# Tail of the odd layer: order of the last output adds, turn-backs, final norm and row stores

A Trainium2 kernel in raw Bass, reviewed for correctness before it was run.

## The reference

~~~python
import math
import jax, jax.numpy as jnp
from jax import lax
import numpy as np
D_MODEL = 1024
BATCH = 1
SEQ = 512
DEPTH = 2
EXPAND = 2
D_INNER = EXPAND * D_MODEL
HEAD_DIM = 64
ROPE_THETA = 500000.0
ROPE_DIM = HEAD_DIM // 4
BLOCK = 128
EPS = 1e-6
DA_WIDTH = D_INNER // 2
DA_VDIM = 2 * HEAD_DIM
DA_HEADS = DA_WIDTH // DA_VDIM
HG_WIDTH = D_INNER - DA_WIDTH
HG_EXPAND = 128
HG_HEADS = HG_WIDTH // HG_EXPAND
HG_CHUNK = 64
SW_HEADS = D_INNER // HEAD_DIM
SW_KV_HEADS = SW_HEADS // 8
SW_WINDOW = 128
N_EVEN = (DEPTH + 1) // 2
N_ODD = DEPTH // 2
EVEN_SIZES = (DA_WIDTH, DA_WIDTH, DA_WIDTH, DA_WIDTH,
              HG_WIDTH, HG_WIDTH, HG_WIDTH, HG_WIDTH, HG_WIDTH)
ODD_SIZES = (D_INNER, SW_KV_HEADS * HEAD_DIM, SW_KV_HEADS * HEAD_DIM, D_INNER)
EVEN_IN = sum(EVEN_SIZES)
ODD_IN = sum(ODD_SIZES)
kernel_name = "hybrid_diffattn_hgrn2_swa_encoder"
def rmsnorm(x, w):
    xf = x.astype(jnp.float32)
    y = xf * lax.rsqrt(jnp.mean(xf * xf, axis=-1, keepdims=True) + EPS)
    return (y * w.astype(jnp.float32)).astype(x.dtype)
def split_cols(t, sizes):
    idx = [int(v) for v in np.cumsum(sizes)[:-1]]
    return jnp.split(t, idx, axis=-1)
def rope_tables(seq):
    inv = ROPE_THETA ** (-jnp.arange(0, ROPE_DIM, 2, dtype=jnp.float32) / ROPE_DIM)
    ang = jnp.arange(seq, dtype=jnp.float32)[:, None] * inv[None, :]
    return jnp.cos(ang), jnp.sin(ang)
def partial_rope(x, cos, sin):
    c = cos[None, :, None, :].astype(x.dtype)
    s = sin[None, :, None, :].astype(x.dtype)
    x1 = x[..., :ROPE_DIM // 2]
    x2 = x[..., ROPE_DIM // 2:ROPE_DIM]
    return jnp.concatenate([x1 * c - x2 * s, x2 * c + x1 * s, x[..., ROPE_DIM:]], axis=-1)
def differential_attention(q, k, v, lam_p, lam_init, subln_w, cos, sin):
    B, S, _ = q.shape
    H = DA_HEADS
    n = S // BLOCK
    q = partial_rope(q.reshape(B, S, 2 * H, HEAD_DIM), cos, sin).reshape(B, S, H, 2, HEAD_DIM)
    k = partial_rope(k.reshape(B, S, 2 * H, HEAD_DIM), cos, sin).reshape(B, S, H, 2, HEAD_DIM)
    v = v.reshape(B, S, H, DA_VDIM)
    lp = lam_p.astype(jnp.float32)
    lam = jnp.exp(jnp.sum(lp[0] * lp[1])) - jnp.exp(jnp.sum(lp[2] * lp[3])) + lam_init
    scale = HEAD_DIM ** -0.5
    qb = q.reshape(B, n, BLOCK, H, 2, HEAD_DIM).transpose(1, 0, 2, 3, 4, 5)
    def one_block(qx):
        s = jnp.einsum('bqhcd,bkhcd->bhcqk', qx, k, preferred_element_type=jnp.float32) * scale
        p = jax.nn.softmax(s, axis=-1)
        a = p[:, :, 0] - lam * p[:, :, 1]
        return jnp.einsum('bhqk,bkhv->bqhv', a.astype(v.dtype), v)
    o = lax.map(one_block, qb).transpose(1, 0, 2, 3, 4).reshape(B, S, H, DA_VDIM)
    o = rmsnorm(o, subln_w) * (1.0 - lam_init)
    return o.reshape(B, S, DA_WIDTH)
def hgrn2_chunk_scan(q, log_f, k, v):
    B, S, H, dk = q.shape
    dv = v.shape[-1]
    C = HG_CHUNK
    n = S // C
    def to_chunks(t):
        return t.reshape(B, n, C, H, t.shape[-1]).transpose(1, 0, 3, 2, 4)
    qc, gc, kc, vc = to_chunks(q), to_chunks(log_f), to_chunks(k), to_chunks(v)
    G = jnp.cumsum(gc, axis=3)
    tril = jnp.tril(jnp.ones((C, C), dtype=bool))[None, None, :, :, None]
    def step(state, xs):
        qb, Gb, kb, vb = xs
        diff = Gb[:, :, :, None, :] - Gb[:, :, None, :, :]
        decay = jnp.exp(jnp.where(tril, diff, -jnp.inf))
        A = jnp.einsum('bhtd,bhsd,bhtsd->bhts', qb, kb, decay)
        o = jnp.einsum('bhts,bhsv->bhtv', A, vb)
        o = o + jnp.einsum('bhtd,bhdv->bhtv', qb * jnp.exp(Gb), state)
        g_last = Gb[:, :, -1]
        k_dec = kb * jnp.exp(g_last[:, :, None, :] - Gb)
        new_state = jnp.exp(g_last)[..., None] * state + jnp.einsum('bhsd,bhsv->bhdv', k_dec, vb)
        return new_state, o
    s0 = jnp.zeros((B, H, dk, dv), jnp.float32)
    _, o = lax.scan(step, s0, (qc, G, kc, vc))
    return o.transpose(1, 0, 3, 2, 4).reshape(B, S, H, dv)
def hgrn2_bidirectional(q, f_fwd, f_bwd, i, lb, norm_w):
    B, S, _ = q.shape
    shp = (B, S, HG_HEADS, HG_EXPAND)
    qf = jax.nn.silu(q.astype(jnp.float32)).reshape(shp)
    vf = i.astype(jnp.float32).reshape(shp)
    def gates(z, lb_d):
        z = z.astype(jnp.float32).reshape(shp)
        lb_d = lb_d.reshape(HG_HEADS, HG_EXPAND)
        log_f = jnp.logaddexp(jnp.log(lb_d), jnp.log1p(-lb_d) + jax.nn.log_sigmoid(z))
        key = (1.0 - lb_d) * jax.nn.sigmoid(-z)
        return log_f, key
    lf_f, k_f = gates(f_fwd, lb[0])
    o_f = hgrn2_chunk_scan(qf, lf_f, k_f, vf)
    lf_b, k_b = gates(f_bwd, lb[1])
    rev = lambda t: jnp.flip(t, axis=1)
    o_b = rev(hgrn2_chunk_scan(rev(qf), rev(lf_b), rev(k_b), rev(vf)))
    o = rmsnorm(o_f + o_b, norm_w)
    return o.reshape(B, S, HG_WIDTH).astype(q.dtype)
def window_gqa_with_sink(q, k, v, sink, cos, sin):
    B, S, _ = q.shape
    Hkv = SW_KV_HEADS
    G = SW_HEADS // Hkv
    n = S // BLOCK
    q = partial_rope(q.reshape(B, S, SW_HEADS, HEAD_DIM), cos, sin)
    k = partial_rope(k.reshape(B, S, Hkv, HEAD_DIM), cos, sin)
    v = v.reshape(B, S, Hkv, HEAD_DIM)
    def banded(t):
        tp = jnp.pad(t, ((0, 0), (BLOCK, BLOCK), (0, 0), (0, 0))).reshape(B, n + 2, BLOCK, Hkv, HEAD_DIM)
        band = jnp.concatenate([tp[:, :-2], tp[:, 1:-1], tp[:, 2:]], axis=2)
        return band.transpose(1, 0, 2, 3, 4)
    qb = q.reshape(B, n, BLOCK, Hkv, G, HEAD_DIM).transpose(1, 0, 2, 3, 4, 5)
    kb, vb = banded(k), banded(v)
    sink_g = sink.astype(jnp.float32).reshape(Hkv, G)[None, :, :, None, None]
    q_idx = jnp.arange(BLOCK)[:, None]
    k_off = jnp.arange(3 * BLOCK)[None, :] - BLOCK
    in_window = jnp.abs(k_off - q_idx) <= SW_WINDOW
    scale = HEAD_DIM ** -0.5
    def one_block(args):
        blk, qx, kx, vx = args
        s = jnp.einsum('bqhgd,bkhd->bhgqk', qx, kx, preferred_element_type=jnp.float32) * scale
        key_pos = blk * BLOCK + k_off
        valid = in_window & (key_pos >= 0) & (key_pos < S)
        s = jnp.where(valid, s, -jnp.inf)
        m = jnp.maximum(jnp.max(s, axis=-1, keepdims=True), sink_g)
        p = jnp.exp(s - m)
        p = p / (jnp.sum(p, axis=-1, keepdims=True) + jnp.exp(sink_g - m))
        return jnp.einsum('bhgqk,bkhd->bqhgd', p.astype(vx.dtype), vx)
    o = lax.map(one_block, (jnp.arange(n), qb, kb, vb))
    return o.transpose(1, 0, 2, 3, 4, 5).reshape(B, S, SW_HEADS * HEAD_DIM)
def even_layer(x, norm_w, w_in, w_out, lam_p, lam_init, subln_w, hg_norm_w, lb, cos, sin):
    h = rmsnorm(x, norm_w)
    proj = jnp.einsum('bsd,de->bse', h, w_in)
    qa, ka, va, ga, qh, ffw, fbw, ih, gh = split_cols(proj, EVEN_SIZES)
    oa = differential_attention(qa, ka, va, lam_p, lam_init, subln_w, cos, sin) * jax.nn.silu(ga)
    ob = hgrn2_bidirectional(qh, ffw, fbw, ih, lb, hg_norm_w) * jax.nn.silu(gh)
    return jnp.einsum('bse,ed->bsd', jnp.concatenate([oa, ob], axis=-1), w_out)
def odd_layer(x, norm_w, w_in, w_out, sink, cos, sin):
    h = rmsnorm(x, norm_w)
    proj = jnp.einsum('bsd,de->bse', h, w_in)
    qc, kc, vc, gc = split_cols(proj, ODD_SIZES)
    oc = window_gqa_with_sink(qc, kc, vc, sink, cos, sin) * jax.nn.silu(gc)
    return jnp.einsum('bse,ed->bsd', oc, w_out)
def setup_inputs(seed: int = 0) -> dict:
    key = jax.random.key(seed)
    ks = jax.random.split(key, 16)
    f32 = jnp.float32
    nrm = lambda k, shp, sc: jax.random.normal(k, shp, f32) * sc
    return {
        "x": nrm(ks[0], (BATCH, SEQ, D_MODEL), 1.0),
        "norm_even": 1.0 + nrm(ks[1], (N_EVEN, D_MODEL), 0.02),
        "w_in_even": nrm(ks[2], (N_EVEN, D_MODEL, EVEN_IN), D_MODEL ** -0.5),
        "lambda_qk": nrm(ks[3], (N_EVEN, 4, HEAD_DIM), 0.1),
        "subln_w": 1.0 + nrm(ks[4], (N_EVEN, DA_VDIM), 0.02),
        "hgrn_norm_w": 1.0 + nrm(ks[5], (N_EVEN, HG_EXPAND), 0.02),
        "hgrn_lb_logits": nrm(ks[6], (2, N_EVEN, HG_WIDTH), 0.5),
        "w_out_even": nrm(ks[7], (N_EVEN, D_INNER, D_MODEL), D_INNER ** -0.5),
        "norm_odd": 1.0 + nrm(ks[8], (N_ODD, D_MODEL), 0.02),
        "w_in_odd": nrm(ks[9], (N_ODD, D_MODEL, ODD_IN), D_MODEL ** -0.5),
        "sink_logits": nrm(ks[10], (N_ODD, SW_HEADS), 0.5),
        "w_out_odd": nrm(ks[11], (N_ODD, D_INNER, D_MODEL), D_INNER ** -0.5),
        "final_norm": 1.0 + nrm(ks[12], (D_MODEL,), 0.02),
    }
def reference(x, norm_even, w_in_even, lambda_qk, subln_w, hgrn_norm_w, hgrn_lb_logits,
              w_out_even, norm_odd, w_in_odd, sink_logits, w_out_odd, final_norm):
    S = x.shape[1]
    cos, sin = rope_tables(S)
    lb_cum = jnp.cumsum(jax.nn.softmax(hgrn_lb_logits.astype(jnp.float32), axis=1), axis=1)
    lb_all = lb_cum - lb_cum[:, :1]
    for layer in range(DEPTH):
        j = layer // 2
        if layer % 2 == 0:
            lam_init = 0.8 - 0.6 * math.exp(-0.3 * layer)
            x = x + even_layer(x, norm_even[j], w_in_even[j], w_out_even[j], lambda_qk[j],
                               lam_init, subln_w[j], hgrn_norm_w[j], lb_all[:, j], cos, sin)
        else:
            x = x + odd_layer(x, norm_odd[j], w_in_odd[j], w_out_odd[j], sink_logits[j], cos, sin)
    return rmsnorm(x, final_norm)
_drawn_inputs = setup_inputs
def setup_inputs(seed=0):
    import zlib
    import numpy as np
    out = dict(_drawn_inputs(seed))
    spreads = {}
    factors = {'norm_even': 3.165,
     'lambda_qk': 8.0,
     'subln_w': 8.0,
     'hgrn_norm_w': 6.455,
     'norm_odd': 8.0,
     'sink_logits': 8.0,
     'final_norm': 2.893}
    for name, (base, spread) in spreads.items():
        noise = np.random.default_rng([zlib.crc32(name.encode()), seed]).standard_normal(out[name].shape)
        drawn = base * np.exp(spread * noise) if base else spread * noise
        out[name] = __import__('jax').numpy.asarray(drawn.astype(out[name].dtype))
    for name, factor in factors.items():
        out[name] = (out[name] * factor).astype(out[name].dtype)
    return out
~~~

## The kernel before

This version passed the check below.

Parts that the change does not touch are left out, as marked.

~~~python
from contextlib import ExitStack
import numpy as np
import concourse.bass as bass
from concourse import mybir
ALU = mybir.AluOpType
ACT = mybir.ActivationFunctionType
AX_X = mybir.AxisListType.X
F32 = mybir.dt.float32
F32R = mybir.dt.float32r
BF16 = mybir.dt.bfloat16
U8 = mybir.dt.uint8
P = 128
SEQ = 512
DM = 1024
KT = DM // P
DI = 2 * DM
HD = 64
ROPE = HD // 4
NC = SEQ // P
HEADS = 8
PAIRS = 16
LEVELS = 7
ORDER = (6, 5, 0, 1, 2, 3, 4)
LP = P + 1
WARM = 9
ODD_FIRST = (DI, DI + 2 * P, 0)
SCALE = HD ** -0.5
LAM_INIT = 0.8 - 0.6 * 1.0
EPS = 1e-6
MASKED = -1e30
EXP_LOG = "natural_log_exp_and_others"
DMA = 16
SWAP = list(range(ROPE // 2, ROPE)) + list(range(ROPE // 2)) + list(range(ROPE, 32))
# ... lines 34 to 42 left out
class Bank:
    def __init__(self, nc, ctx, name, per=0, lead=0, tensor=None):
        self.t = ctx.enter_context(nc.psum_tensor(f"bank_{name}", [P, SEQ], F32)) if tensor is None else tensor
        self.full = Count(ctx.enter_context(nc.semaphore(f"{name}_full")), per, lead)
        self.free = Count(ctx.enter_context(nc.semaphore(f"{name}_free")), per, lead)
# ... lines 48 to 53 left out
class Root:
    def __init__(self, nc, ctx, name, xT, ones, eps, squares, rstd):
        sem = lambda s: Count(ctx.enter_context(nc.semaphore(f"{name}_{s}")))
# ... lines 57 to 80 left out
class Unscaled:
    def __init__(self, nc, ctx, name, xT, w, hH, hL):
        sem = lambda s: Count(ctx.enter_context(nc.semaphore(f"{name}_{s}")))
        self.high, self.low = map(sem, ("high", "low"))
        self.xT, self.w, self.hH, self.hL = xT, w, hH, hL
    def split_high(self, act, k, of=None):
        of = self.xT[:, k] if of is None else of
        act.activation(self.hH[:, k], of, ACT.Copy, scale=self.w[:, k:k + 1]).then_inc(self.high.sem, 1)
    def split_low(self, dve, k, of=None):
        of = self.xT[:, k] if of is None else of
        dve.wait_ge(self.high.sem, self.high.at(0, k + 1))
        dve.scalar_tensor_tensor(out=self.hL[:, k], in0=of, scalar=self.w[:, k:k + 1],
                                 in1=self.hH[:, k].bitcast(F32), op0=ALU.mult,
                                 op1=ALU.subtract).then_inc(self.low.sem, 1)
class Handover:
    def __init__(self, nc, ctx, xT, wn, ones, eps, rstd):
        self.hH = ctx.enter_context(nc.sbuf_tensor("hH", [P, KT, SEQ], F32R))
        self.hL = ctx.enter_context(nc.sbuf_tensor("hL", [P, KT, SEQ], F32R))
        tensors = [ctx.enter_context(nc.psum_tensor(f"bank_proj{b}", [P, SEQ], F32)) for b in range(2)]
        self.tensors = tensors
        self.PB = [Bank(nc, ctx, "odd_proj0", 6, 2, tensors[0]), Bank(nc, ctx, "odd_proj1", 2, 3, tensors[1])]
        self.raw = Unscaled(nc, ctx, "unscaled", xT, wn[:, 1], self.hH, self.hL)
        self.rms = Root(nc, ctx, "rms_next", xT, ones, eps, None, rstd)
        self.w_landed = [Count(ctx.enter_context(nc.semaphore(f"odd_weights{i}_landed")), 1,
                               (1, 1, 2, 1)[i], DMA) for i in range(4)]
        self.rope_landed = Count(ctx.enter_context(nc.semaphore("rope_again_landed")), unit=DMA)
        self.third_high, self.third_low = (Count(ctx.enter_context(nc.semaphore(f"third_weights_{part}")))
# ... lines 108 to 114 left out
def even_layer(nc, w_raw, w_hi, w_lo, wn, rstd, xT, eye, ones, rope, eps, x, w_in, w_out, norm, lam, subln, hgw,
               rope_d, levels_d, eye_d, w_in_next, norm_next, over):
    with ExitStack() as ctx:
        sb = lambda name, shape, dt=F32: ctx.enter_context(nc.sbuf_tensor(name, shape, dt))
        sem = lambda name, *a, **k: Count(ctx.enter_context(nc.semaphore(name)), *a, **k)
# ... lines 120 to 160 left out
        PB = [Bank(nc, ctx, f"proj{b}", 3, 1, (*over.tensors, None)[b]) for b in range(3)]
        S = [Bank(nc, ctx, "score0", 10, 0), Bank(nc, ctx, "score1", 10, 0)]
        O, W = Bank(nc, ctx, "out", 6, -4), Bank(nc, ctx, "wide", 4, -3)
        T = Bank(nc, ctx, "turn", 8, 0)
        XB = [S[0], S[1], T, O, W, PB[2], S[0], S[1]]
        KEPT = (1, 2, 5, 3, 4)
# ... lines 167 to 206 left out
        SECTION = {1: 5, 2: 6, 3: 7, 4: 4, 5: 8, 6: 3, 7: 0, 8: 1, 9: 2}
# ... lines 208 to 228 left out
        LATE = {4: (PB[0], 3), 5: (PB[1], 3), 6: (PB[2], 3), 7: (W, 3)}
        LAST = {0: (S[0], 1), 1: (S[1], 1), 2: (PB[2], 4), 3: (T, 1), 4: (W, 0), 5: (O, 0), 6: (S[0], 2), 7: (S[1], 2)}
# ... lines 231 to 909 left out
        def _(dve):
# ... lines 911 to 940 left out
            def last_lambda():
# ... lines 942 to 944 left out
                dve.wait_ge(lam_steps.sem, lam_steps.at(0, 4))
                dve.tensor_scalar(lam_t, lam_t, LAM_INIT, None, ALU.add).then_inc(lam_steps.sem, 1)
                dve.wait_ge(lam_steps.sem, lam_steps.at(0, 5))
                dve.wait_ge(ready.sem, ready.at(0, 6))
# ... lines 949 to 1018 left out
            def rotate(h, n):
# ... lines 1020 to 1034 left out
                if n == 7:
                    dve.tensor_scalar(parts[:, 0], turned[:, 0], SCALE, None, ALU.mult).then_inc(roped.sem, 1)
                    dve.wait_ge(roped.sem, roped.at(h, i + 4))
                    dve.scalar_tensor_tensor(out=parts[:, 1], in0=turned[:, 0], scalar=SCALE,
# ... lines 1039 to 1338 left out
def odd_layer(nc, w_raw, w_hi, w_lo, rstd, xT, eye, rope, eps, w_in, w_out, norm_out, sink_d, band_d, out, over):
    with ExitStack() as ctx:
        sb = lambda name, shape, dt=F32: ctx.enter_context(nc.sbuf_tensor(name, shape, dt))
        sem = lambda name, *a, **k: Count(ctx.enter_context(nc.semaphore(name)), *a, **k)
        SLOTS = 4
# ... lines 1344 to 1363 left out
        sink, neg_sink = sb("sink", [P, 2 * PAIRS]), sb("neg_sink", [P, 2 * PAIRS])
        row_squares, row_rstd = sb("row_squares", [P, NC, 2]), sb("row_rstd", [P, NC])
        band = sb("band", [P, 3 * P])
        lowest = sb("lowest", [P, 2, 2])
        w_final = soft[:, :, :].rearrange("p a t -> p (a t)")
        rows = [w[:, :, :].rearrange("p k c -> p (k c)") for w in w_raw]
        swapped = vt[:].rearrange("p (t q) -> p t q", q=P)
        neg_max = small[:, 16:32]
        row_sum, weight = small[:, 32:48], small[:, 48:64]
        PB = over.PB
        S = [Bank(nc, ctx, f"odd_score{a}", 8) for a in range(2)]
        T = [Bank(nc, ctx, f"odd_turn{a}", 8, a) for a in range(2)]
        O, W = Bank(nc, ctx, "odd_out", 4), Bank(nc, ctx, "odd_wide", 6, -5)
# ... lines 1377 to 1398 left out
        pair_high, pair_low = sem("pair_y_high"), sem("pair_y_low")
        row_turned, row_squared, row_rooted = ([sem(f"pair{p}_rows_{what}") for p in range(2)]
                                               for what in ("turned", "squared", "rooted"))
        row_weighted = sem("rows_weighted")
        kept_vector, kept_scalar = sem("rows_kept_vector"), sem("rows_kept_scalar")
        final_landed, stores = sem("final_norm_landed", unit=DMA), sem("stored", unit=DMA)
        ROWS = {(0, 0): (S[0], 10), (1, 0): (S[1], 10), (0, 1): (W, 10), (1, 1): (O, 5),
                (2, 0): (T[0], 10), (3, 0): (PB[0], 7), (2, 1): (T[1], 10), (3, 1): (PB[1], 4)}
        ADDED = {(0, 0): ((O, 4), (S[0], 9)), (0, 1): ((S[1], 9), (W, 9)),
                 (1, 0): ((PB[0], 6), (T[0], 9)), (1, 1): ((T[1], 9), (PB[1], 3))}
        TWO = {(0, 0): (O, 4), (0, 2): (S[0], 9), (0, 4): (S[1], 9), (0, 6): (W, 9),
# ... lines 1410 to 1437 left out
        def _(sp):
# ... lines 1439 to 1464 left out
                    for i in range(2):
                        sp.dma_start(qs[HD * i:HD * i + HD, half, c, :].bitcast(F32),
                                     parts[HD * c:HD * c + HD, i, :].bitcast(F32)).then_inc(q_moved.sem, DMA)
            def move_k(g, roped_to):
                sp.wait_ge(roped.sem, roped.at(0, roped_to))
                for c in range(2):
                    to = ks[:, (2 * g + c) * 2 * SEQ:(2 * g + c + 1) * 2 * SEQ].rearrange("p (i t) -> p i t", i=2)
                    for i in range(2):
                        sp.dma_start(to[HD * i:HD * i + HD].bitcast(F32),
                                     parts[HD * c:HD * c + HD, :, :].bitcast(F32)).then_inc(k_moved.sem, DMA)
            load(0, 1)
            sp.dma_start(sink[:], sink_d.broadcast_to([P, 2 * PAIRS])).then_inc(landed.sem, DMA)
            sp.dma_start(band[:], band_d).then_inc(landed.sem, DMA)
            move_k(0, -10)
            move_q(0, 0, -5)
            load(0, 2)
            load(0, 3)
            move_k(1, 0)
            def iteration(h, zeroth, last):
                for n in (4,) if zeroth else (3, 4):
                    if last:
                        load_last(n - 3)
                    else:
                        load(h, n)
                if S[1].full.due(h, 0):
                    sp.wait_ge(S[1].full.sem, S[1].full.at(h, 0))
                sp.sem_inc(load_go.sem, 1)
                move_q(h, 1, 5)
                if not last:
                    load(h, 5)
                    load(h, 6)
                    load_out(h, 0)
                    load_out(h, 1)
                    sp.wait_ge(S[1].full.sem, S[1].full.at(h, tile_use(0, 3)))
                    sp.sem_inc(load_go.sem, 1)
                    move_q(h, 0, 10)
            iteration(0, True, False)
            with sp.Fori(1, HEADS - 1) as h:
                iteration(h, False, False)
            iteration(HEADS - 1, False, True)
            sp.dma_start(w_final, norm_out.broadcast_to([P, DM])).then_inc(final_landed.sem, DMA)
            for t, scalar_n, vector_n in ((0, 0, 2), (1, 1, 3)):
                if scalar_n:
                    sp.wait_ge(kept_scalar.sem, kept_scalar.at(0, scalar_n))
                sp.wait_ge(kept_vector.sem, kept_vector.at(0, vector_n))
                sp.dma_start(out[t * P:(t + 1) * P, :], rows[t]).then_inc(stores.sem, DMA)
            for t, i, kept, n in ((2, 0, kept_scalar, 2), (2, 1, kept_vector, 4), (3, 1, kept_vector, 5)):
                sp.wait_ge(kept.sem, kept.at(0, n))
                sp.dma_start(out[t * P:(t + 1) * P, i * SEQ:(i + 1) * SEQ],
                             rows[t][:, i * SEQ:(i + 1) * SEQ]).then_inc(stores.sem, DMA)
            sp.wait_ge(stores.sem, stores.at(0, 6))
        @block.tensor
        def _(pe):
            def proj(h, n, first=0, end=KT):
                bank, use = bank_of(h, n)
                if first == 0:
                    if n == -3:
                        pe.wait_ge(over.third_low.sem, over.third_low.at(0, 1))
                    else:
                        pe.wait_ge(w_low.sem, w_low.at(h, n))
                    if bank.free.due(h, use - 1):
                        pe.wait_ge(bank.free.sem, bank.free.at(h, use - 1))
                s = slot(n)
                for k in range(first, end):
                    mm = split_product(pe, bank[:], w_hi[s][:, k], w_lo[s][:, k], hH[:, k], hL[:, k],
                                       k == 0, k == KT - 1)
                if end == KT:
                    mm.then_inc(bank.full.sem, through(h, n))
            def scores(h, half, t):
                lo, n = window(t)
                if t == 0:
                    pe.wait_ge(q_moved.sem, q_moved.at(h, 4 * half))
                for a in range(2):
                    if S[a].free.due(h, tile_use(half, t) - 1):
                        pe.wait_ge(S[a].free.sem, S[a].free.at(h, tile_use(half, t) - 1))
                    at, query = S[a][:, 0:n * P], qs[:, half, a, t * P:(t + 1) * P]
                    for part in range(2):
                        keys = ks[:, bass.ds((2 * key_head(h, half) + part) * SEQ + lo * P, n * P)]
                        mm = pe.matmul(at, query, keys, start=part == 0, stop=part == 1)
                    mm.then_inc(S[a].full.sem, 1)
            def turns(h, half, t):
                _, n = window(t)
                for a in range(2):
                    use = tile_use(half, t)
                    pe.wait_ge(softened[a].sem, softened[a].at(h, tile_use(half, t)))
                    if T[a].free.due(h, use - 1):
                        pe.wait_ge(T[a].free.sem, T[a].free.at(h, use - 1))
                    for j in range(n):
                        mm = pe.transpose(T[a][:, j * P:(j + 1) * P], probs[:, t % 2, a, j * P:(j + 1) * P], eye[:])
                    mm.then_inc(T[a].full.sem, 1)
            def values(h, half, t, group):
                lo, n = window(t)
# ... lines 1557 to 1678 left out
            def open_two(p, j, halves=(0, 1)):
# ... lines 1680 to 1682 left out
                for i in halves:
                    split_product(pe, bank[:, pair(i)], w_hi[slot(3)][:, j + i], w_lo[slot(3)][:, j + i],
                                  parts[:, 0, pair(p)], parts[:, 1, pair(p)], i == 0, False)
            def close_two(p, j):
                bank, use = TWO[p, j]
                pe.wait_ge(pair_low.sem, pair_low.at(0, p + 1))
# ... lines 1689 to 1709 left out
            def turn_pair_weight(p):
# ... lines 1711 to 1715 left out
                mm.then_inc(W.full.sem, 1)
            def turn_back(t, i):
                bank, use = ROWS[t, i]
                pe.wait_ge(bank.free.sem, bank.free.at(HEADS - 1, use - 1))
# ... lines 1720 to 1724 left out
            first_head()
            with pe.Fori(1, HEADS // 2) as h:
                iteration(h, 0, 0)
            iteration(HEADS // 2, 1, 0)
            with pe.Fori(HEADS // 2 + 1, HEADS - 1) as h:
                iteration(h, 1, 1)
            iteration(HEADS - 1, 1, 1, last=True)
            turns(HEADS - 1, 0, 3)
            scores(HEADS - 1, 1, 0)
            late_tile(4, W, 4)
            late_tile(5, PB[0], 4)
            values(HEADS - 1, 0, 3, 1)
            turns(HEADS - 1, 1, 0)
            scores(HEADS - 1, 1, 1)
            turn_weight(HEADS - 1, 0, 5)
            late_tile(6, PB[0], 5)
            values(HEADS - 1, 1, 0, 1)
            turns(HEADS - 1, 1, 1)
            scores(HEADS - 1, 1, 2)
            late_tile(7, W, 6)
            values(HEADS - 1, 1, 1, 1)
            add_first_part(6, PB[0])
            add_first_part(7, W)
            turns(HEADS - 1, 1, 2)
            scores(HEADS - 1, 1, 3)
            open_two(1, 0)
            turn_pair_weight(0)
            open_two(0, 2, (0,))
            last_values(2)
            turns(HEADS - 1, 1, 3)
            open_two(0, 2, (1,))
            open_two(0, 4)
            last_values(3)
            open_two(0, 0)
            turn_pair_weight(1)
            close_two(0, 0)
            close_two(0, 2)
            close_two(0, 4)
            close_two(0, 6)
            open_two(1, 2)
            open_two(1, 4)
            turn_back(0, 0)
            turn_back(1, 0)
            close_two(1, 0)
            close_two(1, 2)
            turn_back(0, 1)
            turn_back(1, 1)
            close_two(1, 4)
            turn_back(2, 0)
            turn_back(3, 0)
            close_two(1, 6)
            turn_back(2, 1)
            turn_back(3, 1)
        @block.scalar
        def _(act):
            def high(h, n):
                s = slot(n)
                act.wait_ge(w_in_sem[s].sem, w_in_sem[s].at(h, (n + 2) // SLOTS))
                if n != 1:
                    bank, use = bank_of(h, n - (SLOTS if n > 1 else 3))
                    act.wait_ge(bank.full.sem, bank.full.at(h, use))
                act.activation(w_hi[s][:], w_raw[s][:], ACT.Copy).then_inc(w_high.sem, 1)
            def high_out(h, m):
                act.wait_ge(o_in[m].sem, o_in[m].at(h, 1))
                act.wait_ge(W.full.sem, W.full.at(h, 6))
                act.activation(o_hi[:, m], o_raw[:, m], ACT.Copy).then_inc(o_high.sem, 1)
            def soft_max(h, half, t):
                _, n = window(t)
                for a in range(2):
                    i = 8 * half + 2 * t + a
                    at = probs[:, t % 2, a, 0:n * P]
                    act.wait_ge(S[a].free.sem, S[a].free.at(h, tile_use(half, t)))
                    act.activation(at, at, ACT.Exp, bias=neg_max[:, i:i + 1], scale=-1.0,
                                   accum_out=row_sum[:, i:i + 1]).then_inc(softened[a].sem, 1)
            def high_turn(h, half, t):
                _, n = window(t)
                for a in range(2):
                    act.wait_ge(T[a].full.sem, T[a].full.at(h, tile_use(half, t)))
                    act.activation(probsT[:, 0, 0:n, a], chunked(T[a][:, 0:n * P]),
                                   ACT.Copy).then_inc(probs_high[a].sem, 1)
            def spread_weight(h, half):
                act.wait_ge(weighed.sem, weighed.at(h, 2 * half + 2))
                act.activation(spread[:], weight[:, 8 * half:8 * half + 8].unsqueeze(2).broadcast_to([P, 2 * NC, HD]),
                               ACT.Copy).then_inc(spread_out.sem, 1)
            def swap_halves(h, half, i):
                act.wait_ge(O.full.sem, O.full.at(h, 2 * half + i + 1))
                by_head = O[:].rearrange("p (t a q) -> p t a q", t=2, a=2)
                act.activation(swapped[0:HD, 0:2], by_head[HD:P, :, 0], ACT.Copy).then_inc(swap.sem, 1)
                act.activation(swapped[HD:P, 0:2], by_head[0:HD, :, 1], ACT.Copy).then_inc(swap.sem, 1)
            def high_y(h, half):
                act.wait_ge(scaled_y.sem, scaled_y.at(h, half + 1))
                act.wait_ge(W.full.sem, W.full.at(h, 6))
# ... lines 1817 to 1905 left out
            def high_pair(p):
                act.wait_ge(W.free.sem, W.free.at(HEADS - 1, 7 + p))
                act.wait_ge(W.full.sem, W.full.at(HEADS - 1, 6))
                act.activation(y[:, 1, 0, pair(p)], gated[:, 1, pair(p)], ACT.Copy).then_inc(pair_high.sem, 1)
            def square_rows(p, ats):
                for n, (t, i) in ats:
                    act.wait_ge(row_turned[p].sem, row_turned[p].at(0, n))
                    act.activation(ks[:, (2 * t + i) * SEQ:(2 * t + i + 1) * SEQ], ROWS[t, i][0][:], ACT.Square,
                                   accum_out=row_squares[:, t, i:i + 1]).then_inc(row_squared[p].sem, 1)
            def root_rows(p):
                at = row_rstd[:, 2 * p:2 * p + 2]
                act.wait_ge(row_rooted[p].sem, row_rooted[p].at(0, 1))
                act.activation(at, at, ACT.Ln, bias=eps, scale=1.0 / DM).then_inc(row_rooted[p].sem, 1)
                act.wait_ge(row_rooted[p].sem, row_rooted[p].at(0, 2))
                act.activation(at, at, ACT.Exp, scale=-0.5).then_inc(row_rooted[p].sem, 1)
            def scale_weighted(t, i, n):
                at = rows[t][:, i * SEQ:(i + 1) * SEQ]
                act.wait_ge(row_rooted[t // 2].sem, row_rooted[t // 2].at(0, 3))
                act.wait_ge(row_weighted.sem, row_weighted.at(0, n))
                act.activation(at, at, ACT.Copy, scale=row_rstd[:, t:t + 1]).then_inc(kept_scalar.sem, 1)
            iteration(0, True, False)
            with act.Fori(1, HEADS - 1) as h:
                iteration(h, False, False)
            iteration(HEADS - 1, False, True)
            silu(HEADS - 1, 2, 1)
            act.preload_act_table_set(EXP_LOG)
            high_turn(HEADS - 1, 0, 3)
            soft_max(HEADS - 1, 1, 0)
            spread_weight(HEADS - 1, 0)
            swap_halves(HEADS - 1, 0, 1)
            high_turn(HEADS - 1, 1, 0)
            soft_max(HEADS - 1, 1, 1)
            exp_pair_sink(0)
            high_first_y()
            high_turn(HEADS - 1, 1, 1)
            soft_max(HEADS - 1, 1, 2)
            swap_halves(HEADS - 1, 1, 0)
            high_turn(HEADS - 1, 1, 2)
            spread_pair(0)
            soft_max(HEADS - 1, 1, 3)
            high_turn(HEADS - 1, 1, 3)
            exp_pair_sink(1)
            high_pair(0)
            spread_pair(1)
            swap_last()
            high_pair(1)
            square_rows(0, ((1, (0, 0)), (2, (1, 0)), (3, (0, 1)), (4, (1, 1))))
            root_rows(0)
            square_rows(1, ((1, (2, 0)), (2, (3, 0))))
            scale_weighted(1, 1, 4)
            square_rows(1, ((3, (2, 1)), (4, (3, 1))))
            root_rows(1)
            scale_weighted(2, 0, 5)
            scale_weighted(3, 0, 6)
            act.wait_ge(kept_scalar.sem, kept_scalar.at(0, 3))
            act.dma_start(out[3 * P:4 * P, 0:SEQ], rows[3][:, 0:SEQ]).then_inc(stores.sem, DMA)
        @block.vector
        def _(dve):
            def scale_rope():
                dve.wait_ge(over.rope_landed.sem, over.rope_landed.at(0, 1))
                for i in range(2):
                    dve.tensor_tensor(rope[:, i], rope[:, i], rstd[:], ALU.mult).then_inc(rope_scaled.sem, 1)
                dve.wait_ge(rope_scaled.sem, rope_scaled.at(0, 2))
            def take_values(g):
                dve.wait_ge(PB[1].full.sem, PB[1].full.at(0, g - 2))
                if v_turned.due(0, g):
                    dve.wait_ge(v_turned.sem, v_turned.at(0, g))
                dve.tensor_tensor(vt[:], PB[1][:], rstd[:], ALU.mult).then_inc(PB[1].free.sem, 1)
            def scale_gate(h, n, half, weight_use=None):
                bank, use = bank_of(h, n)
                dve.wait_ge(bank.full.sem, bank.full.at(h, use))
                if weight_use is not None:
                    dve.wait_ge(W.free.sem, W.free.at(h, weight_use))
                dve.tensor_tensor(gate[:, half], bank[:], rstd[:], ALU.mult).then_inc(bank.free.sem, through(h, n))
            ROTATED = {-5: -15, -3: -10, -1: -5, 0: 0, 1: 0, 3: 5}
            def rotate(h, n):
                bank, use = bank_of(h, n)
                i = ROTATED[n]
                dve.wait_ge(bank.full.sem, bank.full.at(h, use))
                if roped.due(h, i):
                    dve.wait_ge(roped.sem, roped.at(h, i))
                dve.tensor_tensor(turned[:, 0], bank[:], rope[:, 0], ALU.mult).then_inc(roped.sem, 1)
                dve.stream_shuffle(turned[:, 1], bank[:], SWAP).then_inc(bank.free.sem, through(h, n))
                dve.wait_ge(bank.free.sem, bank.free.at(h, use))
                dve.tensor_tensor(turned[:, 1], turned[:, 1], rope[:, 1], ALU.mult).then_inc(roped.sem, 1)
                dve.wait_ge(roped.sem, roped.at(h, i + 2))
                dve.tensor_tensor(turned[:, 0], turned[:, 0], turned[:, 1], ALU.add).then_inc(roped.sem, 1)
            def part(h, n):
                i = ROTATED[n]
                dve.wait_ge(roped.sem, roped.at(h, i + 3))
                if n in (-3, 0):
                    dve.wait_ge(k_moved.sem, k_moved.at(0, 4 if n else 8))
                elif n == -1:
                    dve.wait_ge(q_moved.sem, q_moved.at(0, 0))
                elif n > 0:
                    dve.wait_ge(q_moved.sem, q_moved.at(h, 4 * (n // 2)))
# ... lines 2002 to 2089 left out
            dve.wait_ge(landed.sem, landed.at(0, 2))
            dve.tensor_scalar(neg_sink[:], sink[:], -1.0, None, ALU.mult).then_inc(ready.sem, 1)
            dve.wait_ge(ready.sem, ready.at(0, 1))
            rotate(0, -3)
# ... lines 2094 to 2212 left out
            def weigh_pair(p):
                at = slice(8 + 4 * p, 12 + 4 * p)
                dve.wait_ge(pair_exp.sem, pair_exp.at(0, p + 1))
                for a in range(2):
                    dve.wait_ge(softened[a].sem, softened[a].at(HEADS - 1, tile_use(1, 2 * p + 1)))
                dve.tensor_tensor(weight[:, at], weight[:, at], row_sum[:, at], ALU.add).then_inc(pair_weighed.sem, 1)
                dve.wait_ge(pair_weighed.sem, pair_weighed.at(0, 2 * p + 1))
                dve.reciprocal(weight[:, at], weight[:, at]).then_inc(pair_weighed.sem, 1)
            def gate_pair(p):
                dve.wait_ge(PB[1].free.sem, PB[1].free.at(HEADS - 1, 1))
                dve.wait_ge(added.sem, added.at(HEADS - 1, 2 + p + 1))
                if p:
                    dve.wait_ge(PB[1].free.sem, PB[1].free.at(HEADS - 1, 2))
                else:
                    dve.wait_ge(O.free.sem, O.free.at(HEADS - 1, 3))
                dve.tensor_tensor(gated[:, 1, pair(p)], gate[:, 1, pair(p)], summed[:, pair(p)],
                                  ALU.mult).then_inc(pair_gated.sem, 1)
            def weight_pair(p):
                dve.wait_ge(W.full.sem, W.full.at(HEADS - 1, 7 + p))
                dve.wait_ge(pair_gated.sem, pair_gated.at(0, p + 1))
                dve.tensor_tensor(gated[:, 1, pair(p)], gated[:, 1, pair(p)], W[:, pair(p)],
                                  ALU.mult).then_inc(W.free.sem, 1)
            def low_pair(p):
                dve.wait_ge(pair_high.sem, pair_high.at(0, p + 1))
                dve.tensor_tensor(y[:, 1, 1, pair(p)], gated[:, 1, pair(p)], y[:, 1, 0, pair(p)].bitcast(F32),
                                  ALU.subtract).then_inc(pair_low.sem, 1)
            def add_two(p, j):
                bank, use = TWO[p, j]
                dve.wait_ge(bank.full.sem, bank.full.at(HEADS - 1, use))
                dve.tensor_tensor(xT[:, j:j + 2, pair(p)], xT[:, j:j + 2, pair(p)], chunked(bank[:], 2 * P),
                                  ALU.add).then_inc(bank.free.sem, 1)
            def sum_rows(p):
                at = slice(2 * p, 2 * p + 2)
                dve.wait_ge(row_squared[p].sem, row_squared[p].at(0, 4))
                dve.tensor_tensor(row_rstd[:, at], row_squares[:, at, 0], row_squares[:, at, 1],
                                  ALU.add).then_inc(row_rooted[p].sem, 1)
            def weight_rows(t, i, n):
                cols = slice(i * SEQ, (i + 1) * SEQ)
                dve.wait_ge(row_squared[t // 2].sem, row_squared[t // 2].at(0, n))
                dve.tensor_tensor(rows[t][:, cols], ROWS[t, i][0][:], w_final[:, cols],
                                  ALU.mult).then_inc(row_weighted.sem, 1)
            def scale_weighted(t, i, n):
                at = rows[t][:, i * SEQ:(i + 1) * SEQ]
                dve.wait_ge(row_rooted[0].sem, row_rooted[0].at(0, 3))
                dve.wait_ge(row_weighted.sem, row_weighted.at(0, n))
                dve.tensor_scalar(at, at, row_rstd[:, t:t + 1], None, ALU.mult).then_inc(kept_vector.sem, 1)
            def keep_rows(t, i):
                cols = slice(i * SEQ, (i + 1) * SEQ)
                dve.wait_ge(row_rooted[t // 2].sem, row_rooted[t // 2].at(0, 3))
                dve.scalar_tensor_tensor(out=rows[t][:, cols], in0=ROWS[t, i][0][:], scalar=row_rstd[:, t:t + 1],
                                         in1=w_final[:, cols], op0=ALU.mult, op1=ALU.mult).then_inc(kept_vector.sem, 1)
            iteration(0, True, False)
            with dve.Fori(1, HEADS - 1) as h:
                iteration(h, False, False)
            iteration(HEADS - 1, False, True)
            maxima(HEADS - 1, 1, 0)
            weigh(HEADS - 1, 0)
            low_turn(HEADS - 1, 0, 3)
            add_late(4, W, 4)
            add_late(5, PB[0], 4)
            add_halves(HEADS - 1, 0, 1)
            low_turn(HEADS - 1, 1, 0)
            maxima(HEADS - 1, 1, 1)
            shift_pair_sink(0)
            apply_weight(HEADS - 1, 0, 5)
            scale_y(HEADS - 1, 0, HEADS - 1, 5)
            low_first_y()
            low_turn(HEADS - 1, 1, 1)
            maxima(HEADS - 1, 1, 2)
            weigh_pair(0)
            add_late(6, PB[0], 5)
            add_late(7, W, 6)
            maxima(HEADS - 1, 1, 3)
            shift_pair_sink(1)
            low_turn(HEADS - 1, 1, 2)
            add_halves(HEADS - 1, 1, 0)
            gate_pair(0)
            low_turn(HEADS - 1, 1, 3)
            weight_pair(0)
            weigh_pair(1)
            low_pair(0)
            add_last_halves()
            gate_pair(1)
            weight_pair(1)
            add_two(0, 0)
            low_pair(1)
            add_two(0, 2)
            add_two(0, 4)
            add_two(0, 6)
            add_two(1, 0)
            dve.wait_ge(final_landed.sem, final_landed.at(0, 1))
            weight_rows(0, 0, 1)
            add_two(1, 2)
            weight_rows(1, 0, 2)
            weight_rows(0, 1, 3)
            sum_rows(0)
            add_two(1, 4)
            weight_rows(1, 1, 4)
            add_two(1, 6)
            weight_rows(2, 0, 1)
            weight_rows(3, 0, 2)
            scale_weighted(0, 0, 1)
            scale_weighted(0, 1, 3)
            sum_rows(1)
            scale_weighted(1, 0, 2)
            keep_rows(2, 1)
            keep_rows(3, 1)
def hybrid_encoder(nc, x, norm_even, w_in_even, lambda_qk, subln_w, hgrn_norm_w, w_out_even, norm_odd, w_in_odd,
                   sink_logits, w_out_odd, final_norm, rope_d, levels_d, eye_d, band_d, out):
    with ExitStack() as ctx:
        sb = lambda name, shape, dt=F32: ctx.enter_context(nc.sbuf_tensor(name, shape, dt))
        xT = sb("xT", [P, KT, SEQ])
        eye, ones, eps = sb("eye", [P, P]), sb("ones", [P, P]), sb("eps", [P, 1])
        rope = sb("rope", [P, 2, SEQ])
        rstd, wn = sb("rstd", [P, SEQ]), sb("wn", [P, 2, KT])
        w_raw = [sb(f"w_raw{i}", [P, KT, P]) for i in range(3)]
        w_hi, w_lo = ([sb(f"w_{part}{i}", [P, KT, P], F32R) for i in range(3)] for part in ("hi", "lo"))
        over = Handover(nc, ctx, xT, wn, ones[:], eps[:], rstd[:])
        even_layer(nc, w_raw, w_hi, w_lo, wn, rstd, xT, eye, ones[:], rope, eps[:], x, w_in_even,
                   w_out_even, norm_even, lambda_qk, subln_w,
                   hgrn_norm_w, rope_d, levels_d, eye_d, w_in_odd, norm_odd, over)
        odd_layer(nc, w_raw, w_hi, w_lo, rstd, xT, eye, rope, eps[:], w_in_odd, w_out_odd, final_norm, sink_logits,
                  band_d, out, over)
def constants():
    f32 = np.float32
    inv = f32(500000.0) ** (-np.arange(0, ROPE, 2, dtype=f32) / f32(ROPE))
    ang = np.arange(SEQ, dtype=f32)[None, :] * inv[:, None].astype(f32)
    cos, sin = np.cos(ang).astype(f32), np.sin(ang).astype(f32)
    rope = np.zeros((P, 2, SEQ), f32)
    rope[:, 0] = 1.0
    n = ROPE // 2
    for base in (0, HD):
        rope[base:base + n, 0] = rope[base + n:base + 2 * n, 0] = cos
        rope[base:base + n, 1] = -sin
        rope[base + n:base + 2 * n, 1] = sin
    i = np.arange(P)
    levels = np.stack([(i[:, None] >> l + 1 == i[None, :] >> l + 1) & (i[:, None] >> l != i[None, :] >> l)
                       for l in range(LEVELS)], 1).astype(f32)
    q, k = i[:, None], i[None, :]
    band = np.concatenate([np.where(k >= q, 0.0, MASKED), 0.0 * (q + k), np.where(k <= q, 0.0, MASKED)], 1).astype(f32)
    return {"rope": rope, "levels": levels, "eye": np.eye(P, dtype=f32), "band": band}
def kernel(x, norm_even, w_in_even, lambda_qk, subln_w, hgrn_norm_w, hgrn_lb_logits, w_out_even, norm_odd, w_in_odd,
           sink_logits, w_out_odd, final_norm):
    import concourse.bacc as bacc
    from concourse.bass_utils import run_bass_kernel_spmd as run
    x, w_in_even, w_out_even = np.asarray(x), np.asarray(w_in_even), np.asarray(w_out_even)
# ... lines 2359 to 2371 left out
    for name, a in arrays.items():
        feeds[f"in_{name}"] = a = np.ascontiguousarray(a)
        args.append(nc.dram_tensor(f"in_{name}", a.shape, mybir.dt.from_np(a.dtype), kind="ExternalInput").ap())
    args.append(nc.dram_tensor("out", (SEQ, DM), F32, kind="ExternalOutput").ap())
# ... lines 2376 to 2378 left out
~~~

## The change

The tail is made uniform over the four row tiles. The left 512 columns of each tile are weighted by the vector engine and scaled by the scalar engine, while the right 512 columns are finished by one fused `keep_rows` on the vector engine. The tensor engine turns back all of the first pair before it closes the second pair's output tiles. Every half row is stored by itself as soon as it is ready.

~~~diff
--- before.py
+++ after.py
@@ -1502,18 +1502,15 @@
             with sp.Fori(1, HEADS - 1) as h:
                 iteration(h, False, False)
             iteration(HEADS - 1, False, True)
             sp.dma_start(w_final, norm_out.broadcast_to([P, DM])).then_inc(final_landed.sem, DMA)
-            for t, scalar_n, vector_n in ((0, 0, 2), (1, 1, 3)):
-                if scalar_n:
-                    sp.wait_ge(kept_scalar.sem, kept_scalar.at(0, scalar_n))
-                sp.wait_ge(kept_vector.sem, kept_vector.at(0, vector_n))
-                sp.dma_start(out[t * P:(t + 1) * P, :], rows[t]).then_inc(stores.sem, DMA)
-            for t, i, kept, n in ((2, 0, kept_scalar, 2), (2, 1, kept_vector, 4), (3, 1, kept_vector, 5)):
+            for t, i, kept, n in ((0, 0, kept_scalar, 1), (1, 0, kept_scalar, 2), (0, 1, kept_vector, 1),
+                                  (1, 1, kept_vector, 2), (2, 0, kept_scalar, 3), (2, 1, kept_vector, 3),
+                                  (3, 1, kept_vector, 4)):
                 sp.wait_ge(kept.sem, kept.at(0, n))
                 sp.dma_start(out[t * P:(t + 1) * P, i * SEQ:(i + 1) * SEQ],
                              rows[t][:, i * SEQ:(i + 1) * SEQ]).then_inc(stores.sem, DMA)
-            sp.wait_ge(stores.sem, stores.at(0, 6))
+            sp.wait_ge(stores.sem, stores.at(0, 8))
         @block.tensor
         def _(pe):
             def proj(h, n, first=0, end=KT):
                 bank, use = bank_of(h, n)
@@ -1762,18 +1759,15 @@
             close_two(0, 4)
             close_two(0, 6)
             open_two(1, 2)
             open_two(1, 4)
-            turn_back(0, 0)
-            turn_back(1, 0)
-            close_two(1, 0)
-            close_two(1, 2)
-            turn_back(0, 1)
-            turn_back(1, 1)
-            close_two(1, 4)
+            for i in range(2):
+                turn_back(0, i)
+                turn_back(1, i)
+            for j in range(0, KT, 2):
+                close_two(1, j)
             turn_back(2, 0)
             turn_back(3, 0)
-            close_two(1, 6)
             turn_back(2, 1)
             turn_back(3, 1)
         @block.scalar
         def _(act):
@@ -1950,15 +1944,15 @@
             swap_last()
             high_pair(1)
             square_rows(0, ((1, (0, 0)), (2, (1, 0)), (3, (0, 1)), (4, (1, 1))))
             root_rows(0)
-            square_rows(1, ((1, (2, 0)), (2, (3, 0))))
-            scale_weighted(1, 1, 4)
-            square_rows(1, ((3, (2, 1)), (4, (3, 1))))
+            scale_weighted(0, 0, 1)
+            scale_weighted(1, 0, 2)
+            square_rows(1, ((1, (2, 0)), (2, (3, 0)), (3, (2, 1)), (4, (3, 1))))
             root_rows(1)
-            scale_weighted(2, 0, 5)
-            scale_weighted(3, 0, 6)
-            act.wait_ge(kept_scalar.sem, kept_scalar.at(0, 3))
+            scale_weighted(2, 0, 3)
+            scale_weighted(3, 0, 4)
+            act.wait_ge(kept_scalar.sem, kept_scalar.at(0, 4))
             act.dma_start(out[3 * P:4 * P, 0:SEQ], rows[3][:, 0:SEQ]).then_inc(stores.sem, DMA)
         @block.vector
         def _(dve):
             def scale_rope():
@@ -2250,13 +2244,8 @@
                 cols = slice(i * SEQ, (i + 1) * SEQ)
                 dve.wait_ge(row_squared[t // 2].sem, row_squared[t // 2].at(0, n))
                 dve.tensor_tensor(rows[t][:, cols], ROWS[t, i][0][:], w_final[:, cols],
                                   ALU.mult).then_inc(row_weighted.sem, 1)
-            def scale_weighted(t, i, n):
-                at = rows[t][:, i * SEQ:(i + 1) * SEQ]
-                dve.wait_ge(row_rooted[0].sem, row_rooted[0].at(0, 3))
-                dve.wait_ge(row_weighted.sem, row_weighted.at(0, n))
-                dve.tensor_scalar(at, at, row_rstd[:, t:t + 1], None, ALU.mult).then_inc(kept_vector.sem, 1)
             def keep_rows(t, i):
                 cols = slice(i * SEQ, (i + 1) * SEQ)
                 dve.wait_ge(row_rooted[t // 2].sem, row_rooted[t // 2].at(0, 3))
                 dve.scalar_tensor_tensor(out=rows[t][:, cols], in0=ROWS[t, i][0][:], scalar=row_rstd[:, t:t + 1],
@@ -2298,24 +2287,21 @@
             low_pair(1)
             add_two(0, 2)
             add_two(0, 4)
             add_two(0, 6)
-            add_two(1, 0)
             dve.wait_ge(final_landed.sem, final_landed.at(0, 1))
             weight_rows(0, 0, 1)
+            weight_rows(1, 0, 2)
+            add_two(1, 0)
+            sum_rows(0)
             add_two(1, 2)
-            weight_rows(1, 0, 2)
-            weight_rows(0, 1, 3)
-            sum_rows(0)
             add_two(1, 4)
-            weight_rows(1, 1, 4)
             add_two(1, 6)
+            keep_rows(0, 1)
+            keep_rows(1, 1)
             weight_rows(2, 0, 1)
+            sum_rows(1)
             weight_rows(3, 0, 2)
-            scale_weighted(0, 0, 1)
-            scale_weighted(0, 1, 3)
-            sum_rows(1)
-            scale_weighted(1, 0, 2)
             keep_rows(2, 1)
             keep_rows(3, 1)
 def hybrid_encoder(nc, x, norm_even, w_in_even, lambda_qk, subln_w, hgrn_norm_w, w_out_even, norm_odd, w_in_odd,
                    sink_logits, w_out_odd, final_norm, rope_d, levels_d, eye_d, band_d, out):
~~~

## The check

The check is the build for the chip, then a run in the instruction-level simulator with its race detector on. The run must end, and the outputs must be finite and agree with the reference within bounds. The ways it can end:

A. it passes
B. a data race: two accesses to the same memory (SBUF, PSUM or DRAM) that nothing orders, a PSUM bank conflict among them
C. a semaphore race: a wait that different increments can meet, or an increment or clear that is not ordered with a wait and can change what the wait sees
D. deadlock or hang: instructions wait on each other for ever, whether the build finds the cycle, the simulator stops, or the run times out
E. NaN or inf turns up in an output or on the way
F. wrong values: finite, but they differ from the reference by more than the check allows
G. a read of memory that was never written or still holds another tile's data, or an access out of bounds
H. the build refuses the kernel: no space, an operand or instruction that the hardware rules do not allow, or a check of the builder such as low-precision accumulation
I. the chip stops the program with an error

## The review, before the run

**Row banks and turn-backs (PE).** The new order is `turn_back` (0,0), (1,0), (0,1), (1,1), then `close_two(1, 0..6)`, then (2,0), (3,0), (2,1), (3,1). Each turn-back waits for its bank with `bank.free.at(HEADS - 1, use - 1)`.
- `S[0]` 9, `S[1]` 9, `W` 9 and `O` 4 come from `add_two(0, *)`.
- `T[0]` 9, `PB[0]` 6, `T[1]` 9 and `PB[1]` 3 come from `add_two(1, *)`.

The order within each pair is unchanged, so the `row_turned[p]` numbers 1 to 4 in `square_rows` still name the right banks. Each `close_two(1, j)` still runs once, after `low_pair(1)`.

**Deadlock.** This is the place to trust least, because all three engines are reordered.
- PE's first four turn-backs need only `add_two(0, 0..6)`. The vector engine issues those before its first new wait.
- `weight_rows(0, 0, 1)` and `weight_rows(1, 0, 2)` need squares 1 and 2, which follow from turn-backs already possible.
- `add_two(1, 0)` needs `close_two(1, 0)`, which now sits after `turn_back(1, 1)`. That turn-back needs only `O` 4, `S[1]` 9 and `W` 9.
- `sum_rows(0)` needs four squares, and PE has issued all four turn-backs by then.
- `root_rows(0)` needs only `sum_rows(0)`. ACT then needs `row_weighted` 1 and 2, both issued before `sum_rows(0)`.
- `keep_rows(0, 1)` needs `row_rooted[0]` at 3, which ACT reaches without any later vector work.
- ACT's `square_rows(1, …)` needs the four `add_two(1, *)`, which precede `keep_rows`.
- `weight_rows(2, 0, 1)`, `sum_rows(1)` and `weight_rows(3, 0, 2)` need only those squares. ACT waits for `row_weighted` 3 and 4 only after `root_rows(1)`.

No cycle remains.

**Counts.**
- `row_weighted`: (0,0)=1, (1,0)=2, (2,0)=3, (3,0)=4. ACT waits for 1, 2, 3, 4 on the same tiles.
- `kept_scalar`: ACT makes 4 increments in the same order. SP waits for 1, 2, 3, and ACT waits for 4 before its own store.
- `kept_vector`: `keep_rows` on (0,1), (1,1), (2,1), (3,1) gives 1 to 4, as SP reads them.
- `stores`: seven on SP and one on ACT give 8 × 16 = 128, which `stores.at(0, 8)` expects. Only the total is awaited, so the order of completion does not matter.
- All eight half tiles of `out` are stored once.

**PSUM sharing.** ACT's square and the vector engine's read of one bank must not overlap. `weight_rows` waits for `row_squared[t // 2]` at its own index. `keep_rows` waits for `row_rooted` 3, which follows all four squares of the pair. While the vector engine reads `T[0]` for (2,0), ACT is on `PB[0]`, `T[1]` or `PB[1]`. Safe.

**SBUF.**
- `rows[t]` halves are disjoint columns. The left half goes from DVE write to ACT in-place scale to store, ordered by `row_weighted` and `kept_scalar`. The right half is written once and stored after `kept_vector`.
- Moving `weight_rows(1, 0, 2)` ahead of `add_two(1, 0)` touches `w_raw[1]`. The pending second-pair matmuls read `w_hi` and `w_lo`, not `w_raw`.
- First-pair turn-backs read xT columns of pair 0 while `add_two(1, *)` writes pair 1.
- `row_rstd` slices 0:2 and 2:4 are separate. `sum_rows(1)` cannot disturb the scaling of pair 0.
- The `final_landed` wait still precedes every read of `w_final`.

**Legality and numerics.** `keep_rows` has one PSUM input and one SBUF input, and the old code already used it. The removed vector-engine `scale_weighted` has no caller left. Both forms compute value × weight × rstd, so only rounding order differs.

Chances: A 93, B 2, C 1, D 2, E 0, F 1, G 0.5, H 0.5, I 0.
Forecast: A

## The result

The version passed the check. It also gave the right result on a Trainium2 chip.

## An earlier try

An earlier version of this change failed with a data race:

~~~text
PsumBankConflict: PSUM bank conflict (core 0): Activation READ(bank_odd_score0) and the earlier DVE READ(bank_odd_score0) both use PSUM bank 2, partitions 0-31, and nothing orders them: the earlier instruction is DVE instruction #1906 and engine Activation is only synchronized with DVE instructions through #1903. Two engines may not access one 2048-byte PSUM bank within the same 32-partition quadrant at the same time, reads included and whether or not their bytes overlap (here partitions 0-127 on DVE and 0-127 on Activation): the bank is one single-ported RAM per partition and the hardware does not arbitrate. On trn2 the NEFF runs to completion and NRT reports TRAINIUM_NC_ERROR_TYPE_PSUM_COLLISION (NRT_EXEC_COMPLETED_WITH_ERR, code 1004), a colliding read can return corrupted data and a colliding Activation or DVE write is mostly dropped; measured for every pairing of a PE write, an Activation read or write and a DVE read or write in one block, clean across quadrants and across banks. Order the two with a semaphore wait, or put them on different banks. (neuron-cc's scheduler fences such pairs, in a pass concourse does not run; Tile serializes the accesses to each PSUM bank.)
[cut]
~~~

From that version to this one:

~~~diff
--- before.py
+++ after.py
@@ -2236,19 +2236,19 @@
                 dve.tensor_tensor(xT[:, j:j + 2, pair(p)], xT[:, j:j + 2, pair(p)], chunked(bank[:], 2 * P),
                                   ALU.add).then_inc(bank.free.sem, 1)
             def sum_rows(p):
                 at = slice(2 * p, 2 * p + 2)
                 dve.wait_ge(row_squared[p].sem, row_squared[p].at(0, 4))
                 dve.tensor_tensor(row_rstd[:, at], row_squares[:, at, 0], row_squares[:, at, 1],
                                   ALU.add).then_inc(row_rooted[p].sem, 1)
             def weight_rows(t, i, n):
                 cols = slice(i * SEQ, (i + 1) * SEQ)
-                dve.wait_ge(row_turned[t // 2].sem, row_turned[t // 2].at(0, n))
+                dve.wait_ge(row_squared[t // 2].sem, row_squared[t // 2].at(0, n))
                 dve.tensor_tensor(rows[t][:, cols], ROWS[t, i][0][:], w_final[:, cols],
                                   ALU.mult).then_inc(row_weighted.sem, 1)
             def keep_rows(t, i):
                 cols = slice(i * SEQ, (i + 1) * SEQ)
                 dve.wait_ge(row_rooted[t // 2].sem, row_rooted[t // 2].at(0, 3))
                 dve.scalar_tensor_tensor(out=rows[t][:, cols], in0=ROWS[t, i][0][:], scalar=row_rstd[:, t:t + 1],
                                          in1=w_final[:, cols], op0=ALU.mult, op1=ALU.mult).then_inc(kept_vector.sem, 1)
             iteration(0, True, False)
             with dve.Fori(1, HEADS - 1) as h:
~~~

## Which parts matter

Each of these was run through the same check:

- the change without its part at lines 1506 to 1511 (from `for t, scalar_n, vector_n in ((0, 0, 2), (1, 1, 3)):`) of the kernel before: failed with a data race ("RaceCondition: Single-core race (core 0) / READ(w_raw0) without proper synchronization with prior op WRITE(w_raw0) which is Activation instruction #1054, but this READ is only synchronized with Activation instructions through #1053. The current op is SDMA packets on HWDGE queue of SP (qSPDynamicHW) engines 0,1,2,3,4,5,6,7,8,9,10,11,12,13,14,15 (#294 on engine 0). / Prior Instruction I-7164 : ACT Activation wait:S[rows_weighted]>=1 out=[dt.float32@w_raw0_set:[[1024, 128], [1, 512]]] in=[dt.float32@w_raw0_set:[[1024, 128], [1, 512]], 0, dt.float32@row_rstd")
- the change without its part at lines 1515 to 1515 (from `sp.wait_ge(stores.sem, stores.at(0, 6))`) of the kernel before: failed with a semaphore race ("SemaphoreRace: SP (I-8037) waits for semaphore $255 stored >= 96, which can be met by SP (I-4485) (incremented it to 16), SP (I-4487) (incremented it to 32), SP (I-4489) (incremented it to 48), SP (I-4491) (incremented it to 64), SP (I-4493) (incremented it to 80), SP (I-4495) (incremented it to 96) and also by SP (I-4489) (incremented it to 48), SP (I-4491) (incremented it to 64), SP (I-4493) (incremented it to 80), SP (I-4495) (incremented it to 96), Activation (I-7190) (incremented it to 112), SP (I-4497) (incremented it to 128): on hardware the wait ")
- the change without its part at lines 2254 to 2258 (from `def scale_weighted(t, i, n):`) of the kernel before: passed the check

## Why

**Square against weighting in one PSUM bank.** This is the place where the earlier try failed. `ROWS[0, 0]` is `S[0]`. ACT squares it in `square_rows`, and the vector engine reads the same bank in `weight_rows`. The earlier version let `weight_rows` wait for `row_turned`, which says only that PE has finished the turn-back. Both readers could then start, and the tool reported `Activation READ(bank_odd_score0) and the earlier DVE READ(bank_odd_score0)` with nothing between them.

Two reads are enough for a conflict. The Trainium skill's page "PSUM — Partial Sum Buffer" says that two engines collide on one bank and quadrant even when both only read.

The passing version waits on `row_squared[t // 2].at(0, n)`, which ACT increments when the square of that very half row completes. That one line is the whole difference between the two versions. The right halves have a later fence: `keep_rows` waits for `row_rooted[t // 2]` at 3, after the four squares of its pair, since `sum_rows` itself waits for `row_squared` at 4.

**A half row scaled in place before its store.** The left half of `rows[0]` is now written by DVE, scaled by ACT and stored by SP. SP waits for `kept_scalar` 1 before that store.

With the old SP loop put back, SP waits only for `kept_vector` 2 and then stores all of `rows[0]`. In the new numbering that value is `keep_rows(1, 1)`, which says nothing of ACT's scaling. The run reported a race on `w_raw0` against an ACT write that had waited for `rows_weighted` at 1, which is `scale_weighted(0, 0, 1)`. Changing who finishes a half therefore forces the store's wait to change too.

**Number of stores.** SP issues seven stores and ACT one, and 8 × 16 = 128. With `stores.at(0, 6)` left in place, the tool reported that `>= 96` can be met by different sets of increments. With the full total, every store must have arrived, so the order in which they complete does not matter.

**Order across the engines.** PE now issues all four first-pair turn-backs before any `close_two(1, j)`. On DVE, `sum_rows(0)` stands after `add_two(1, 0)`, which needs `close_two(1, 0)`, and PE reaches that after `turn_back(1, 1)`. The four squares that `sum_rows(0)` waits for need nothing later on DVE than `add_two(0, 6)`.

The second pair's turn-backs need `T[0]`, `PB[0]`, `T[1]` and `PB[1]` freed. The `add_two(1, *)` calls that free them all precede `keep_rows(0, 1)` and `weight_rows(2, 0, 1)` on DVE.

Suppose `weight_rows(2, 0, 1)` stood before `add_two(1, 0)` on DVE. It would wait for ACT's square of `T[0]`, hence for `turn_back(2, 0)`, which waits for a second-pair add queued behind `weight_rows` itself. That would be a deadlock by reading; it was not run.

**Counts.** `row_weighted`, `kept_scalar` and `kept_vector` each reach 4, in the order in which their waits name tiles.

**Inert part.** Keeping the vector engine's own `scale_weighted` definition changed nothing: that run passed, because nothing there calls it any more.

**Not settled.** The PE, ACT and DVE reorderings were not run one without another. The bodies of `turn_back` and `close_two` are partly left out. The numerical margin and any gain in time are not shown.

## On a chip

The result states that this version also gave the right values on a Trainium2 chip, so little is left open for it beyond other timings. By the skill's PSUM page, colliding reads near the edge of the overlap window can return wrong data without an error being raised, so the ordering rests on the `row_squared` and `row_rooted` waits in the code more than on one clean run.

## The review in hindsight

The forecast was right. The step that decided it was "`weight_rows` waits for `row_squared[t // 2]` at its own index", together with "`keep_rows` waits for `row_rooted` 3, which follows all four squares of the pair". The earlier try failed at exactly the first of these two waits.

The count "128, which `stores.at(0, 8)` expects" and the store's wait on `kept_scalar` are borne out by the two runs that failed with a part put back. No run took out ACT's wait on `row_weighted`.

The ranking is open to question, though the deadlock reading itself was right. The review named deadlock as "the place to trust least" and gave the bank order a short paragraph. The runs shown broke through a bank conflict, a store race and a semaphore race; none hung.

## What to carry to other kernels

When two engines read the same PSUM bank in the same 32-partition quadrant, the producer's semaphore is not enough: the second reader must wait for the first reader's completion, even though neither writes. When a result moves from one engine to another, renumber every wait that names it, and check that each store waits for the last engine that writes those bytes. When stores are split, count them again and wait for the full total, since a smaller threshold can be met by a different set of completions.
